# A change to a kernel

A Trainium2 kernel in Tile for eight cores. Each change is traced through the code before it is run; then its result is given, and at the end why.

## The inputs

From the reference program:

~~~python
D_MODEL = 1024
BATCH = 1
SEQ = 512
DEPTH = 1
DEC_BATCH = 1
DEC_SEQ = 1024
PAST_LEN = 128
HEAD_DIM = 64
N_Q_A = 8
N_KV_A = 2
GROUP_A = N_Q_A // N_KV_A
N_HEADS_B = 8
WIDTH_A = N_Q_A * HEAD_DIM
WIDTH_B = N_HEADS_B * HEAD_DIM
MIX_WIDTH = WIDTH_A + WIDTH_B
KV_WIDTH_A = N_KV_A * HEAD_DIM
IN_PROJ_WIDTH = WIDTH_A + 2 * KV_WIDTH_A + 3 * WIDTH_B
Q_BLOCK = 128
GRID_W = 64
ROPE_AXIS_DIM = HEAD_DIM // 2
ROPE_THETA = 10000.0
NA_KH = 8
NA_KW = 16
D_FF = 2816
CONV_W = 3
PLE_DIM = 256
EPS = 1e-6
kernel_name = "hymba_gqa_natten_convffn_ple_encoder"
_drawn_inputs = setup_float32
def setup_float32(seed: int = 0) -> dict:
    key = jax.random.key(0)
    ks = jax.random.split(key, 24)
    f32 = jnp.float32
    def nrm(k, shape, scale):
        return jax.random.normal(k, shape, f32) * scale
    def gain(k, shape):
        return 1.0 + 0.05 * jax.random.normal(k, shape, f32)
    return {
        "x_prompt": nrm(ks[0], (BATCH, SEQ, D_MODEL), 1.0),
        "x_sample": nrm(ks[1], (DEC_BATCH, DEC_SEQ, D_MODEL), 1.0),
        "p_prompt": nrm(ks[2], (DEPTH, BATCH, SEQ, PLE_DIM), 1.0),
        "p_sample": nrm(ks[3], (DEPTH, DEC_BATCH, DEC_SEQ, PLE_DIM), 1.0),
        "attn_norm": gain(ks[4], (DEPTH, D_MODEL)),
        "w_in": nrm(ks[5], (DEPTH, D_MODEL, IN_PROJ_WIDTH), D_MODEL ** -0.5),
        "q_norm_a": gain(ks[6], (DEPTH, HEAD_DIM)),
        "k_norm_a": gain(ks[7], (DEPTH, HEAD_DIM)),
        "rpb_b": nrm(ks[8], (DEPTH, N_HEADS_B, 2 * NA_KH - 1, 2 * NA_KW - 1), 0.1),
        "out_norm_a": gain(ks[9], (DEPTH, WIDTH_A)),
        "out_norm_b": gain(ks[10], (DEPTH, WIDTH_B)),
        "w_out": nrm(ks[11], (DEPTH, MIX_WIDTH, D_MODEL), MIX_WIDTH ** -0.5),
        "ffn_norm": gain(ks[12], (DEPTH, D_MODEL)),
        "w_up": nrm(ks[13], (DEPTH, D_MODEL, 2 * D_FF), D_MODEL ** -0.5),
        "conv_w": nrm(ks[14], (DEPTH, CONV_W, 2 * D_FF), CONV_W ** -0.5),
        "conv_b": nrm(ks[15], (DEPTH, 2 * D_FF), 0.02),
        "w_down": nrm(ks[16], (DEPTH, D_FF, D_MODEL), D_FF ** -0.5),
        "ple_norm": gain(ks[17], (DEPTH, D_MODEL)),
        "w_ple_gate": nrm(ks[18], (DEPTH, D_MODEL, D_MODEL), D_MODEL ** -0.5),
        "w_ple": nrm(ks[19], (DEPTH, PLE_DIM, D_MODEL), PLE_DIM ** -0.5),
        "final_norm": gain(ks[20], (D_MODEL,)),
    }
def setup_float32(seed=0):
    import zlib
    import numpy as np
    out = dict(_drawn_inputs(seed))
    spreads = {}
    factors = {'conv_b': 4.965, 'ple_norm': 21.724}
    for name, (base, spread) in spreads.items():
        noise = np.random.default_rng([zlib.crc32(name.encode()), seed]).standard_normal(out[name].shape)
        drawn = base * np.exp(spread * noise) if base else spread * noise
        out[name] = __import__('jax').numpy.asarray(drawn.astype(out[name].dtype))
    for name, factor in factors.items():
        out[name] = (out[name] * factor).astype(out[name].dtype)
    return out
def setup_inputs():
    return {k: jnp.asarray(v).astype(jnp.bfloat16) for k, v in setup_float32(0).items()}
~~~

## The kernel

This version passes the check below. Parts that the changes do not touch are left out, as marked.

~~~python
import ml_dtypes
import numpy as np
import concourse.bass as bass
from concourse import mybir
AX8 = ("core_a", "core_b", "hbm")
BF = mybir.dt.bfloat16
F32 = mybir.dt.float32
ALU = mybir.AluOpType
ACT = mybir.ActivationFunctionType
AXL = mybir.AxisListType
NEG = -1.0e30
EPS = 1e-6
# ... lines 13 to 15 left out
D = 1024
KC = 8
DFF = 2816
NI = 22
NTOT = 196
# ... lines 21 to 26 left out
def _rope_consts():
    t = np.arange(1024)
    row, col = (t // 64).astype(np.float32), (t % 64).astype(np.float32)
# ... lines 30 to 35 left out
def _mask_consts():
# ... lines 37 to 40 left out
    cs = np.clip(c - 8, 0, 48)
# ... lines 42 to 47 left out
def kernel(tc, ins, outs):
    nc = tc.nc
    pidv = nc.vector.partition_id()
# ... lines 51 to 57 left out
    blk = np.zeros((128, 128))
# ... lines 59 to 62 left out
    cst_d = nc.inline_tensor(bf(np.concatenate([rev, blk, cm, rm], 1)), name="c_misc")
    pad_d = nc.dram_tensor("rpb_pad", [16, 128], BF)
    seqs = [
        dict(nm="s", ntok=1024, NT=8, blk=128, n=130, x=ins["x_sample"], p=ins["p_sample"], out=outs[1]),
        dict(nm="p", ntok=512, NT=4, blk=64, n=66, x=ins["x_prompt"], p=ins["p_prompt"], out=outs[0]),
    ]
    w_in, w_out, w_up, w_down = ins["w_in"], ins["w_out"], ins["w_up"], ins["w_down"]
    with (
        tc.sbuf_pool(name="perm", bufs=1) as perm,
    ):
# ... lines 73 to 81 stand in the diff
        vecs = perm.tile([128, 3, 128], BF, name="vecs")
        vt = perm.tile([128, 3, 128], F32, name="vt")
        nc.vector.memset(ones[:], 1.0)
        epst = perm.tile([128, 1], F32, name="epst")
        nc.vector.memset(epst[:], EPS)
        nc.scalar.preload_act_table_set("natural_log_exp_and_others")
# ... lines 88 to 102 stand in the diff
        def load_wup(g):
            i0, cnt = wup_g[g]
            for hh in range(2):
                c0 = hh * DFF + i0 * 128
                nc.sync.dma_start(out=wup[g][:, :, hh, :], in_=w_up[0, :, c0 : c0 + cnt * 128].rearrange("(k p) c -> p k c", p=128))
        for q in seqs:
            q["pT"] = perm.tile([128, 2, q["blk"]], BF, name="pT" + q["nm"])
        XO = perm.tile([128, KC, NTOT], BF, name="XO")
        RECV = perm.tile([128, 8, NTOT], BF, name="RECV")
        H = perm.tile([128, KC, NTOT], F32, name="H")
        N2 = perm.tile([128, KC, NTOT], BF, name="N2")
        AC = perm.tile([128, NI, NTOT - 2], BF, name="AC")
        seqs[0]["lo"], seqs[1]["lo"] = 0, 130
        def col(k):
            return vt[:, k // 128, k % 128 : k % 128 + 1]
        CW = lambda tap, ch: (tap * 44 + ch) if tap < 2 else (128 + ch)
        CB = lambda ch: 128 + 44 + ch
        GA, GF, GP, GL, GO = 256, 264, 272, 280, 288
        phB_cm = tc.sbuf_pool(name="phB", bufs=1, side="left")
        phB = phB_cm.__enter__()
        phA_cm = tc.sbuf_pool(name="phA", bufs=1, side="right")
        phA = phA_cm.__enter__()
        if True:
            nc.sync.dma_start(out=ident[:], in_=ident_d[:, :])
            win = phA.tile([128, KC, 6, 64], BF, name="win")
# ... lines 128 to 130 left out
            for q in seqs:
                q["xn"] = phA.tile([128, q["NT"], D], BF, name="xn" + q["nm"])
            def load_x(q, t, cnt):
                src = q["x"][0, t * 128 : (t + cnt) * 128, :].rearrange("(t p) d -> p t d", p=128)
                nc.sync.dma_start(out=q["xn"][:, t : t + cnt, :], in_=src)
            def load_vec(nm, r0):
                src = ins[nm]
                src = src[0] if len(src.shape) == 2 else src
# ... lines 139 to 155 left out
            for vn, v0 in (("ffn_norm", GF), ("ple_norm", GP), ("final_norm", GL)):
                src = ins[vn]
                src = src[0] if len(src.shape) == 2 else src
# ... lines 159 to 168 left out
            for ri in range(2):
                src = bass.AP(pad_d, (1 - ri) * 128, [[1, 64], [128, 14], [1, 64]])
# ... lines 171 to 173 left out
            for tap in range(3):
                src = ins["conv_w"][0, tap].rearrange("(r c) -> r c", c=128)
# ... lines 176 to 178 left out
            def vec_T(j, rows):
                pt = ps_tile([128, 128], BF)
                nc.tensor.transpose(pt[:, 0:rows], vecs[0:rows, j, :], ident[0:rows, 0:rows])
                nc.vector.tensor_copy(vt[:, j, 0:rows], pt[:, 0:rows])
# ... lines 183 to 186 left out
            for k in range(KC):
                nc.vector.tensor_scalar(win[:, k], win[:, k], vga[:, k : k + 1], None, ALU.mult)
            nc.vector.tensor_scalar(win[:, :, 1, :], win[:, :, 1, :], 0.125, None, ALU.mult)
            nc.vector.tensor_scalar(gq[:, 0, :], gq[:, 0, :], 0.125, None, ALU.mult)
            gsw = phA.tile([128, 2, 64], BF, name="gsw")
            gv = gq[:].rearrange("p a (b h f) -> p (a b) h f", b=2, h=2)
            gw = gsw[:].rearrange("p a (b h f) -> p (a b) h f", b=2, h=2)
            for hh in range(2):
                nc.vector.tensor_copy(gw[:, :, hh, :], gv[:, :, 1 - hh, :])
            CG = phA.tile([128, 8, 2, 64], BF, name="CG")
            SG = phA.tile([128, 8, 2, 64], BF, name="SG")
# ... lines 198 to 268 stand in the diff
                mp = phB.tile([128, 2], F32, name="mp")
                nc.vector.memset(m4[:], 0.0)
                nc.vector.tensor_reduce(m4[:, 0:2], nb_of["s"][:].rearrange("p t a -> p a t"), AXL.X, ALU.max)
                nc.vector.tensor_reduce(mp[:], nb_of["p"][:].rearrange("p t a -> p a t"), AXL.X, ALU.max)
                nc.vector.tensor_tensor(m4[:, 0:2], m4[:, 0:2], mp[:], ALU.max)
                nc.vector.tensor_reduce(m4[0:15, 2:3], rp[0:15, 48:79], AXL.X, ALU.max, apply_absolute_value=True)
                nc.vector.tensor_copy(mb[:], m4[:])
                pm = ps_tile([1, 3, 128], BF)
                for a in range(3):
                    nc.tensor.transpose(pm[:, a, :], mb[:, a : a + 1], ident[:])
                fl = phB.tile([1, 8], F32, name="fl")
                fi = phB.tile([1, 1], mybir.dt.int32, name="fi")
                nc.vector.tensor_reduce(fl[:, 0:3], pm[:], AXL.X, ALU.max)
                nc.vector.scalar_tensor_tensor(fl[:, 3:4], fl[:, 0:1], 64.0, fl[:, 1:2], ALU.mult, ALU.add)
                nc.vector.tensor_scalar(fl[:, 3:4], fl[:, 3:4], LIMIT * 16.0, None, ALU.is_le)
                nc.vector.tensor_scalar(fl[:, 4:5], fl[:, 2:3], 20.0, None, ALU.is_le)
                nc.vector.tensor_tensor(fl[:, 5:6], fl[:, 3:4], fl[:, 4:5], ALU.mult)
# ... lines 286 to 292 stand in the diff
            TA = phB.tile([128, 6, 128], BF, name="TA")
            TB = phB.tile([128, 6, 128], BF, name="TB")
            def bias_tables():
                for T, ds_ in ((TA, [3, 2, 1, 0, -1, None]), (TB, [None, 1, 0, -1, -2, -3])):
                    st = st_tile([128, 8, 128])
                    for b, d in enumerate(ds_):
# ... lines 299 to 302 left out
                        nc.tensor.matmul(st[:, b, :], lhsT=blk_.rearrange("p a c -> p (a c)"), rhs=revm, start=True, stop=True)
# ... lines 304 to 309 left out
            def to_send(q):
                NT, blk_, n = q["NT"], q["blk"], q["n"]
                oc, send = q["oc"], SEND[:, :, q["lo"] : q["lo"] + n]
                per = 512 // blk_
                for c in range(NT // 4):
                    po = ps_tile([128, 512], BF)
                    for i in range(4):
                        nc.tensor.transpose(po[:, i * 128 : (i + 1) * 128], oc[:, 4 * c + i].rearrange("p a d -> p (a d)"), ident[:])
                    nc.vector.tensor_copy(send[:, c * per : (c + 1) * per, 1 : 1 + blk_], po[:].rearrange("p (b t) -> p b t", t=blk_))
                nc.vector.tensor_copy(send[:, 1:8, 0], send[:, 0:7, blk_])
                nc.vector.tensor_copy(send[:, 0:7, n - 1], send[:, 1:8, 1])
# ... lines 321 to 328 stand in the diff
                        rng.append((0, 4, TA[:, 3 - j : 7 - j] if j >= 2 else TB[:, 2 - j : 6 - j]))
                    elif j < 4:
                        rng.append((0, j + 3, TA[:, 3 - j : 6]))
                    else:
                        rng.append((j - 2, 8, TB[:, 0 : 10 - j]))
                def a_pair(c, j):
                    st = st_tile([128, 2, 512])
                    for u in range(2):
                        nc.tensor.matmul(st[:, u, :], lhsT=QK[0:64, 1, (j + u) * 128 : (j + u + 1) * 128], rhs=QK[0:64, 0, c * 512 : (c + 1) * 512], start=True, stop=True)
                    nc.scalar.activation(PA[c][:, j : j + 2, :], st[:], ACT.Exp)
                def b_keys(j):
                    i0, i1, tab = rng[j]
                    w = (i1 - i0) * 128
                    st = st_tile([128, 1024])
# ... lines 343 to 351 left out
                def pv_a(c):
                    acc = ps_tile([128, 4, 65])
                    for i in range(4):
                        for j in range(NT):
                            nc.tensor.matmul(acc[:, i, :], lhsT=PA[c][:, j, i * 128 : (i + 1) * 128], rhs=V[:, j, 0, :], start=j == 0, stop=j == NT - 1)
                    norm_out(acc, 4 * c, 0)
                def pv_b(c):
                    acc = ps_tile([128, 4, 65])
                    for i in range(4 * c, 4 * c + 4):
                        js = [j for j in range(NT) if rng[j][0] <= i < rng[j][1]]
                        for j in js:
                            o = (i - rng[j][0]) * 128
                            nc.tensor.matmul(acc[:, i - 4 * c, :], lhsT=PB[:, j, o : o + 128], rhs=V[:, j, 1, :], start=j == js[0], stop=j == js[-1])
                    norm_out(acc, 4 * c, 1)
                if NT == 8:
# ... lines 367 to 396 stand in the diff
                    st = st_tile([128, ntok])
                    for c0 in range(0, ntok, 512):
                        nc.tensor.matmul(st[:, c0 : c0 + 512], lhsT=QK[0:64, 0, i * 128 : (i + 1) * 128], rhs=QK[0:64, 1, c0 : c0 + 512], start=True, stop=True)
                    nc.vector.tensor_reduce(NM[:, i, 64:65], st[:], AXL.X, ALU.max, negate=True)
                def b_tile(i):
                    r0 = 2 * i
                    if ntok == 512 or r0 <= 2:
# ... lines 404 to 410 left out
                    st = st_tile([128, w])
                    for c0 in range(0, w, 512):
                        c1 = min(c0 + 512, w)
# ... lines 414 to 425 stand in the diff
                        nc.scalar.copy(PT[:, 0:np_, :], pt[:, 0:np_, :])
                    acc = ps_tile([128, 64])
                    for j in range(np_):
                        nc.tensor.matmul(acc[:], lhsT=PT[:, j, :], rhs=V[:, p0 + j, 1, 0:64], start=j == 0, stop=j == np_ - 1)
                    rc = phB.tile([128, 1], F32, tag="rcB", bufs=3, name="rcB")
                    nc.vector.reciprocal(rc[:], smB[:, i : i + 1])
                    nc.scalar.activation(oc[:, i, 1, :], acc[:], ACT.Copy, scale=rc[:])
                for c in range(NT // 4):
                    for i in range(4 * c, 4 * c + 4):
                        s_a(i)
                    pm = ps_tile([128, 512], BF)
                    for i in range(4):
                        nc.tensor.transpose(pm[:, i * 128 : (i + 1) * 128], NM[:, 4 * c + i, :], ident[:])
# ... lines 439 to 445 stand in the diff
                            nc.tensor.matmul(st[:, u, :], lhsT=K2[:, (j + u) * 128 : (j + u + 1) * 128], rhs=Q2[:, c * 512 : (c + 1) * 512], start=True, stop=True)
                        nc.scalar.activation(PA[:, j : j + 2, :], st[:], ACT.Exp)
                    for i in range(4 * c + 2, 4 * c + 4):
                        b_tile(i)
                    acc = ps_tile([128, 4, 65])
                    for i in range(4):
                        for j in range(NT):
                            nc.tensor.matmul(acc[:, i, :], lhsT=PA[:, j, i * 128 : (i + 1) * 128], rhs=V[:, j, 0, :], start=j == 0, stop=j == NT - 1)
# ... lines 454 to 476 stand in the diff
            for g in range(1, 5):
                wup.append(phR.tile([128, KC, 2, wup_g[g][1] * 128], BF, name=f"wup{g}"))
# ... lines 479 to 488 stand in the diff
                    to_send(q)
            with tc.collective(replica_groups=GROUPS, shared_outs=[RECV[:]], sems=1) as cc:
                (sem,) = cc.sems
                inc = cc.remote_dma_broadcast_einops(RECV[:], SEND[:], remote_sem=sem, rearrange="R p S n -> S p R n")
                cc.wait_inc(sem, inc, acquire=[RECV[:]])
            phB_cm.__exit__(None, None, None)
            phL_cm = tc.sbuf_pool(name="phL", bufs=1, side="left", reuse_waits="tile")
            phL = phL_cm.__enter__()
            psum_cm.__exit__(None, None, None)
# ... lines 498 to 534 stand in the diff
                nc.vector.tensor_tensor(sq[:], RECV[:], RECV[:], ALU.mult)
# ... lines 536 to 557 stand in the diff
                        nc.tensor.matmul(st[:, hh, 0:n], lhsT=wup[g][:, k, hh, io * 128 : (io + 1) * 128], rhs=N2[:, k, lo : lo + n], start=k == 0, stop=k == KC - 1)
                for hh in range(2):
                    ch = hh * NI + i
                    tt = perm.tile([128, 194], BF, tag=f"cv{hh}", bufs=3, name="cv")[:, 0 : n - 2]
                    nc.scalar.activation(tt, st[:, hh, 1 : n - 1], ACT.Identity, scale=col(CW(1, ch)), bias=col(CB(ch)))
                    res.append(tt)
                for tap, o in ((0, 0), (2, 2)):
                    for hh in range(2):
                        tt = res[hh]
                        nc.vector.scalar_tensor_tensor(tt, st[:, hh, o : o + n - 2], col(CW(tap, hh * NI + i)), tt, ALU.mult, ALU.add)
                gg = perm.tile([128, 194], BF, tag="gg", bufs=3, name="gg")[:, 0 : n - 2]
# ... lines 569 to 628 stand in the diff
            phR_cm.__exit__(None, None, None)
            phL_cm.__exit__(None, None, None)
~~~

## The check

Each version is built for the chip and then run in the instruction-level simulator with its race detector on. The run must end, and the outputs must be finite and agree with the reference within bounds. A version can fail by a data race, a semaphore race, a deadlock, NaN or inf, wrong values, a read of memory that it has not written, or a refusal by the build. The simulator fills memory that was never written with NaN and refuses most reads of bytes that still belong to an earlier tile. Tile gives a tile its slot at its first write; tiles of one tag take their slots in the order in which the code first writes them, while other ready work may be reordered; a deadlock over slots is found when the kernel is built.

## Change 1, to the kernel above

~~~diff
--- before.py
+++ after.py
@@ -73,9 +73,9 @@
         psum_cm = tc.psum_pool(name="psum", bufs=1)
         psum = psum_cm.__enter__()
         def ps_tile(shape, dt=F32):
-            return psum.tile(shape, dt, tag="ps", bufs=4, name="ps")
+            return psum.tile(shape, dt, tag="ps", bufs=2, name="ps")
         def st_tile(shape, dt=F32):
-            return psum.tile(shape, dt, tag="st", bufs=2, name="st")
+            return psum.tile(shape, dt, tag="st", bufs=3, name="st")
         ident = perm.tile([128, 128], BF, name="ident")
         ones = perm.tile([128, 128], BF, name="ones")
         cst = perm.tile([128, 330], BF, name="cst")
@@ -88,15 +88,6 @@
         def act_rsqrt(out, in_, denom):
             nc.scalar.activation(out, in_, ACT.Ln, scale=1.0 / denom, bias=epst[:])
             nc.scalar.activation(out, out, ACT.Exp, scale=-0.5)
-        def dve_rsqrt(pool, out, x, shape, tag):
-            t = pool.tile(shape, F32, tag=tag, bufs=1, name="rst")
-            oi, xi = out.bitcast(mybir.dt.int32), x.bitcast(mybir.dt.int32)
-            nc.vector.tensor_scalar(oi, xi, 1, None, ALU.arith_shift_right)
-            nc.vector.tensor_scalar(oi, oi, -1.0, float(0x5F3759DF), ALU.mult, ALU.add)
-            for _ in range(2):
-                nc.vector.scalar_tensor_tensor(t[:], out, -0.5, out, ALU.mult, ALU.mult)
-                nc.vector.tensor_tensor(t[:], t[:], x, ALU.mult)
-                nc.vector.scalar_tensor_tensor(out, t[:], 1.5, out, ALU.add, ALU.mult)
         wout = perm.tile([128, 8, D], BF, tag="wout", name="wout")
         wup_g = [(g * 4, min(4, NI - g * 4)) for g in range(6)]
         wup = [perm.tile([128, KC, 2, cnt * 128], BF, name=f"wup{g}") for g, (i0, cnt) in enumerate(wup_g[:1])]
@@ -198,71 +189,83 @@
             for a in range(2):
                 nc.vector.tensor_tensor(CG[:, :, a, :], rope[:, 0], gq[:, a : a + 1, :].to_broadcast([128, 8, 64]), ALU.mult)
                 nc.vector.tensor_tensor(SG[:, :, a, :], rope[:, 1], gsw[:, a : a + 1, :].to_broadcast([128, 8, 64]), ALU.mult)
-            def phase1_proj(q):
+            nb_of = {}
+            def proj_tiles(q):
                 NT, ntok, nm = q["NT"], q["ntok"], q["nm"]
-                xT = phA.tile([128, KC, ntok + 2], BF, name="xT" + nm)
-                q["xT"] = xT
-                nc.gpsimd.memset(xT[:, :, 0:1], 0.0)
-                nc.gpsimd.memset(xT[:, :, ntok + 1 : ntok + 2], 0.0)
-                qk = phA.tile([128, NT, 2, 2, 64], BF, name="qk" + nm)
-                V = phB.tile([128, NT, 2, 65], BF, name="V" + nm)
-                q["V"] = V
-                nc.gpsimd.memset(V[:, :, :, 64:65], 1.0)
-                QK = phB.tile([128, 2, ntok], BF, name="QK" + nm)
-                q["QK"] = QK
-                nb = phB.tile([128, NT, 2], F32, name="nb" + nm)
-                nb_of[nm] = nb
-                ssx = phA.tile([128, NT], F32, name="ssx" + nm)
-                rx = phA.tile([128, NT], F32, name="rx" + nm)
-                def trans(t):
-                    xt = q["xn"][:, t, :]
-                    pt = psum.tile([128, KC, 128], BF, tag="st", bufs=2, name="pt")
-                    for k in range(KC):
-                        nc.tensor.transpose(pt[:, k, :], xt[:, k * 128 : (k + 1) * 128], ident[:])
-                    nc.vector.tensor_copy(xT[:, :, 1 + t * 128 : 1 + (t + 1) * 128], pt[:])
-                    junk = phA.tile([128, D], BF, tag="junk", bufs=1, name="junk")
-                    nc.scalar.activation(junk[:], xt, ACT.Square, accum_out=ssx[:, t : t + 1])
-                    act_rsqrt(rx[:, t : t + 1], ssx[:, t : t + 1], D)
-                trans(0)
-                for t in range(NT):
-                    if t + 1 < NT:
-                        trans(t + 1)
-                    pp = ps_tile([128, 6, 64])
-                    for k in range(KC):
-                        nc.tensor.matmul(pp[:], lhsT=xT[:, k, 1 + t * 128 : 1 + (t + 1) * 128], rhs=win[:, k], start=k == 0, stop=k == KC - 1)
-                    nc.vector.tensor_scalar(qk[:, t], pp[:, 0:4, :], rx[:, t : t + 1], None, ALU.mult)
-                    nc.scalar.activation(V[:, t, :, 0:64], pp[:, 4:6, :], ACT.Copy, scale=rx[:, t : t + 1])
-                    if t % 4 == 3:
-                        g0 = t - 3
-                        raw = qk[:, g0 : t + 1, :, 0, :].rearrange("p t a d -> p (t a) d")
-                        cgv = CG[:, g0 : t + 1].rearrange("p t a d -> p (t a) d")
-                        sq = phA.tile([128, 8, 64], BF, tag="rsq", bufs=2, name="sq")
-                        t1 = phA.tile([128, 8, 64], BF, tag="rt1", bufs=2, name="t1")
-                        t2 = phA.tile([128, 8, 64], BF, tag="rt2", bufs=2, name="t2")
-                        rs = phA.tile([128, 8], F32, tag="rrs", bufs=2, name="rs")
-                        nc.vector.tensor_tensor(sq[:], raw, raw, ALU.mult)
-                        nc.vector.tensor_reduce(rs[:], sq[:], AXL.X, ALU.add)
-                        act_rsqrt(rs[:], rs[:], 64)
-                        nc.vector.tensor_tensor(t1[:], raw, cgv, ALU.mult)
-                        for a in range(2):
-                            rv = qk[:, g0 : t + 1, a, 0, :].rearrange("p t (b h f) -> p t b h f", b=2, h=2)
-                            sv = SG[:, g0 : t + 1, a, :].rearrange("p t (b h f) -> p t b h f", b=2, h=2)
-                            ov = t2[:].rearrange("p (t a) (b h f) -> p t a b h f", a=2, b=2, h=2)[:, :, a]
-                            for hh in range(2):
-                                nc.vector.tensor_tensor(ov[:, :, :, hh, :], rv[:, :, :, 1 - hh, :], sv[:, :, :, hh, :], ALU.mult)
-                        nc.vector.tensor_tensor(t1[:], t1[:], t2[:], ALU.add)
-                        nc.vector.tensor_tensor(raw, t1[:], rs[:].unsqueeze(2).to_broadcast([128, 8, 64]), ALU.mult)
-                        pq = ps_tile([128, 2, 512], BF)
-                        for a in range(2):
-                            for j in range(4):
-                                nc.tensor.transpose(pq[:, a, j * 128 : (j + 1) * 128], qk[:, g0 + j, a].rearrange("p a d -> p (a d)"), ident[:])
-                        cs = slice(g0 * 128, (t + 1) * 128)
-                        nc.vector.tensor_copy(QK[:, :, cs], pq[:])
-                        rb = qk[:, g0 : t + 1, :, 1, :].rearrange("p t a d -> p (t a) d")
-                        sb = phA.tile([128, 8, 64], BF, tag="rsq", bufs=2, name="sqb")
-                        nc.gpsimd.tensor_tensor(sb[:], rb, rb, ALU.mult)
-                        nc.vector.tensor_reduce(nb[:, g0 : t + 1, :].rearrange("p t a -> p (t a)"), sb[:], AXL.X, ALU.add)
-                nc.vector.tensor_copy(XO[:, :, q["lo"] : q["lo"] + q["n"]], xT[:, :, bass.ds(pidv * q["blk"], q["n"])])
+                q["xT"] = phA.tile([128, KC, ntok + 2], BF, name="xT" + nm)
+                nc.gpsimd.memset(q["xT"][:, :, 0:1], 0.0)
+                nc.gpsimd.memset(q["xT"][:, :, ntok + 1 : ntok + 2], 0.0)
+                q["qk"] = phA.tile([128, NT, 2, 2, 64], BF, name="qk" + nm)
+                q["V"] = phB.tile([128, NT, 2, 65], BF, name="V" + nm)
+                nc.gpsimd.memset(q["V"][:, :, :, 64:65], 1.0)
+                q["QK"] = phB.tile([128, 2, ntok], BF, name="QK" + nm)
+                nb_of[nm] = phB.tile([128, NT, 2], F32, name="nb" + nm)
+                q["ssx"] = phA.tile([128, NT], F32, name="ssx" + nm)
+                q["rx"] = phA.tile([128, NT], F32, name="rx" + nm)
+            def trans(q, t, on_act):
+                xt, xT, ssx, rx = q["xn"][:, t, :], q["xT"], q["ssx"], q["rx"]
+                pt = psum.tile([128, KC, 128], BF, tag="st", bufs=3, name="pt")
+                for k in range(KC):
+                    nc.tensor.transpose(pt[:, k, :], xt[:, k * 128 : (k + 1) * 128], ident[:])
+                dst = xT[:, :, 1 + t * 128 : 1 + (t + 1) * 128]
+                if on_act:
+                    nc.scalar.copy(dst, pt[:])
+                else:
+                    nc.vector.tensor_copy(dst, pt[:])
+                junk = phA.tile([128, D], BF, tag="junk", bufs=1, name="junk")
+                nc.scalar.activation(junk[:], xt, ACT.Square, accum_out=ssx[:, t : t + 1])
+                act_rsqrt(rx[:, t : t + 1], ssx[:, t : t + 1], D)
+            def project(q, t):
+                xT, rx = q["xT"], q["rx"]
+                pp = ps_tile([128, 6, 64])
+                for k in range(KC):
+                    nc.tensor.matmul(pp[:], lhsT=xT[:, k, 1 + t * 128 : 1 + (t + 1) * 128], rhs=win[:, k], start=k == 0, stop=k == KC - 1)
+                nc.vector.tensor_scalar(q["qk"][:, t], pp[:, 0:4, :], rx[:, t : t + 1], None, ALU.mult)
+                nc.scalar.activation(q["V"][:, t, :, 0:64], pp[:, 4:6, :], ACT.Copy, scale=rx[:, t : t + 1])
+            def rope_group(q, g0):
+                qk, QK, nb = q["qk"], q["QK"], nb_of[q["nm"]]
+                t = g0 + 3
+                raw = qk[:, g0 : t + 1, :, 0, :].rearrange("p t a d -> p (t a) d")
+                cgv = CG[:, g0 : t + 1].rearrange("p t a d -> p (t a) d")
+                sq = phA.tile([128, 16, 64], BF, tag="rsq", bufs=1, name="sq")
+                t1 = phA.tile([128, 8, 64], BF, tag="rt1", bufs=2, name="t1")
+                t2 = phA.tile([128, 8, 64], BF, tag="rt2", bufs=2, name="t2")
+                rs = phA.tile([128, 8], F32, tag="rrs", bufs=2, name="rs")
+                sv = sq[:].rearrange("p (t a b) d -> p t a b d", a=2, b=2)
+                for half in range(2):
+                    hs = slice(g0 + 2 * half, g0 + 2 * half + 2)
+                    nc.gpsimd.tensor_tensor(sv[:, 2 * half : 2 * half + 2], qk[:, hs], qk[:, hs], ALU.mult)
+                nc.vector.tensor_reduce(rs[:], sv[:, :, :, 0, :].rearrange("p t a d -> p (t a) d"), AXL.X, ALU.add)
+                nc.vector.tensor_reduce(nb[:, g0 : t + 1, :].rearrange("p t a -> p (t a)"), sv[:, :, :, 1, :].rearrange("p t a d -> p (t a) d"), AXL.X, ALU.add)
+                act_rsqrt(rs[:], rs[:], 64)
+                nc.vector.tensor_tensor(t1[:], raw, cgv, ALU.mult)
+                for a in range(2):
+                    rv = qk[:, g0 : t + 1, a, 0, :].rearrange("p t (b h f) -> p t b h f", b=2, h=2)
+                    gv_ = SG[:, g0 : t + 1, a, :].rearrange("p t (b h f) -> p t b h f", b=2, h=2)
+                    ov = t2[:].rearrange("p (t a) (b h f) -> p t a b h f", a=2, b=2, h=2)[:, :, a]
+                    for hh in range(2):
+                        nc.vector.tensor_tensor(ov[:, :, :, hh, :], rv[:, :, :, 1 - hh, :], gv_[:, :, :, hh, :], ALU.mult)
+                nc.vector.tensor_tensor(t1[:], t1[:], t2[:], ALU.add)
+                nc.vector.tensor_tensor(raw, t1[:], rs[:].unsqueeze(2).to_broadcast([128, 8, 64]), ALU.mult)
+                pq = ps_tile([128, 2, 512], BF)
+                for a in range(2):
+                    for j in range(4):
+                        nc.tensor.transpose(pq[:, a, j * 128 : (j + 1) * 128], qk[:, g0 + j, a].rearrange("p a d -> p (a d)"), ident[:])
+                nc.vector.tensor_copy(QK[:, :, g0 * 128 : (t + 1) * 128], pq[:])
+            def project_all():
+                tiles = [(q, t) for q in seqs for t in range(q["NT"])]
+                for q in seqs:
+                    proj_tiles(q)
+                for u in range(2):
+                    trans(*tiles[u], False)
+                for u, (q, t) in enumerate(tiles):
+                    if u + 2 < len(tiles):
+                        trans(*tiles[u + 2], u % 3 == 2)
+                    project(q, t)
+                    if u in (4, 8):
+                        rope_group(seqs[0], u - 4)
+                    if u == 11:
+                        rope_group(seqs[1], 0)
             def flag_of():
                 m4 = phB.tile([128, 4], F32, name="m4")
                 mb = phB.tile([128, 4], BF, name="mb")
@@ -286,7 +289,6 @@
                 nc.vector.tensor_tensor(fi[:], fl[:, 5:6], safeA[0:1, 2:3], ALU.mult)
                 return nc.values_load(fi[0:1, 0:1], engines=ENGS, min_val=0, max_val=1)
             safeA = phB.tile([128, 4], F32, name="safeA")
-            nb_of = {}
             nc.vector.tensor_reduce(safeA[:, 0:2], gq[:], AXL.X, ALU.max, apply_absolute_value=True)
             nc.vector.scalar_tensor_tensor(safeA[:, 2:3], safeA[:, 0:1], 64.0, safeA[:, 1:2], ALU.mult, ALU.mult)
             nc.vector.tensor_scalar(safeA[:, 2:3], safeA[:, 2:3], LIMIT, None, ALU.is_le)
@@ -321,8 +323,8 @@
             def attn_fast(q):
                 NT, ntok, nm = q["NT"], q["ntok"], q["nm"]
                 QK, V, oc = q["QK"], q["V"], q["oc"]
-                PA = [phB.tile([128, NT, 512], BF, tag="PA", bufs=2, name="PA") for c in range(NT // 4)]
-                PB = phB.tile([128, NT, NT // 4 * 384 if NT == 8 else 512], BF, tag="PBf", bufs=1, name="PBf")
+                PA = [phB.tile([128, NT, 512], BF, tag="PA" + nm, bufs=NT // 4, name="PA") for c in range(NT // 4)]
+                PB = phB.tile([128, NT, 768 if NT == 8 else 512], BF, tag="PB" + nm, bufs=1, name="PBf")
                 rng = []
                 for j in range(NT):
                     if NT == 4:
@@ -367,30 +369,32 @@
                     for j in range(4):
                         a_pair(0, 2 * j)
                         b_keys(j)
-                    pv_a(0)
                     for j in range(4, 8):
                         b_keys(j)
                         a_pair(1, 2 * j - 8)
-                    pv_b(0)
-                    pv_b(1)
-                    pv_a(1)
                 else:
                     for j in range(4):
                         b_keys(j)
                         if j % 2 == 0:
                             a_pair(0, j)
-                    pv_b(0)
-                    pv_a(0)
+                def values():
+                    for c in range(NT // 4):
+                        pv_a(c)
+                        pv_b(c)
+                return values
             def attn_safe(q):
                 NT, ntok, nm = q["NT"], q["ntok"], q["nm"]
                 QK, V, oc = q["QK"], q["V"], q["oc"]
-                Q2 = phB.tile([65, ntok], BF, tag="Q2", bufs=1, name="Q2")
-                K2 = phB.tile([65, ntok], BF, tag="K2", bufs=1, name="K2")
+                scr = phB.tile([128, NT, 768], BF, tag="PBs", bufs=1, name="scr") if NT == 8 else phB.tile([128, 8, 768], BF, tag="PBs", bufs=1, name="scr")
+                scr = scr[:].rearrange("p a b -> p (a b)")
+                Q2, K2 = scr[0:65, 0:ntok], scr[0:65, 1024 : 1024 + ntok]
+                NM = scr[:, 2048 : 2048 + NT * 128].rearrange("p (t d) -> p t d", d=128)
+                PBb = [scr[:, 3072 + 640 * z : 3712 + 640 * z] for z in range(2)]
+                PTb = [scr[:, 4352 + 640 * z : 4992 + 640 * z].rearrange("p (j d) -> p j d", d=128) for z in range(2)]
                 nc.vector.memset(K2[64:65, :], 1.0)
                 nc.vector.tensor_copy(Q2[0:64, :], QK[0:64, 0, :])
                 nc.vector.tensor_copy(K2[0:64, :], QK[0:64, 1, :])
-                NM = phB.tile([128, NT, 128], BF, tag="NM", bufs=1, name="NM")
-                nc.vector.memset(NM[:], 0.0)
+                nc.vector.memset(NM, 0.0)
                 nmB = phB.tile([128, NT], F32, tag="nmB", bufs=1, name="nmB")
                 smB = phB.tile([128, NT], F32, tag="smB", bufs=1, name="smB")
                 def s_a(i):
@@ -414,12 +418,12 @@
                         nc.tensor.matmul(st[:, c0:c1], lhsT=revm, rhs=tab[:, c0:c1], start=True, stop=False)
                         nc.tensor.matmul(st[:, c0:c1], lhsT=QK[64:128, 0, i * 128 : (i + 1) * 128], rhs=QK[64:128, 1, p0 * 128 + c0 : p0 * 128 + c1], start=False, stop=True)
                     nc.vector.tensor_reduce(nmB[:, i : i + 1], st[:], AXL.X, ALU.max, negate=True)
-                    P = phB.tile([128, 640], BF, tag="PB", bufs=2, name="PB")
+                    P = PBb[i % 2]
                     nc.scalar.activation(P[:, 0:w], st[:], ACT.Exp, bias=nmB[:, i : i + 1], accum_out=smB[:, i : i + 1])
                     pt = ps_tile([128, 5, 128], BF)
                     for j in range(np_):
                         nc.tensor.transpose(pt[:, j, :], P[:, j * 128 : (j + 1) * 128], ident[:])
-                    PT = phB.tile([128, 5, 128], BF, tag="PBT", bufs=2, name="PBT")
+                    PT = PTb[i % 2]
                     if i % 2 == 0:
                         nc.vector.tensor_copy(PT[:, 0:np_, :], pt[:, 0:np_, :])
                     else:
@@ -439,7 +443,7 @@
                     nc.vector.tensor_copy(Q2[64:65, c * 512 : (c + 1) * 512], pm[64:65, :])
                     for i in range(4 * c, 4 * c + 2):
                         b_tile(i)
-                    PA = phB.tile([128, NT, 512], BF, tag="PA", bufs=2, name="PA")
+                    PA = phB.tile([128, NT, 512], BF, tag="PA" + nm, bufs=NT // 4, name="PA")
                     for j in range(0, NT, 2):
                         st = st_tile([128, 2, 512])
                         for u in range(2):
@@ -454,23 +458,17 @@
                     rc = phB.tile([128, 4], F32, tag="rcA", bufs=3, name="rcA")
                     nc.vector.reciprocal(rc[:], acc[:, :, 64])
                     nc.vector.tensor_tensor(oc[:, 4 * c : 4 * c + 4, 0, :], acc[:, :, 0:64], rc[:].unsqueeze(2).to_broadcast([128, 4, 64]), ALU.mult)
-            phase1_proj(seqs[0])
-            phase1_proj(seqs[1])
+            project_all()
             bias_tables()
             safe = flag_of()
             for hh in range(2):
                 nc.sync.dma_start(out=wout[hh * 64 : hh * 64 + 64], in_=w_out[0, hh * 512 : hh * 512 + 512, :].rearrange("(r p) c -> p r c", p=64))
             load_wup(0)
-            vec_T(0, 88)
-            vec_T(1, 88)
-            vec_T(2, 40)
+            pr = perm.tile([128, 4, 256], BF, tag="yt", name="pr")
+            for z, q in enumerate(seqs):
+                nc.sync.dma_start(out=pr[0 : q["blk"], z], in_=q["p"][0, 0])
             for q in seqs:
-                pr = phA.tile([128, 256], BF, name="pr" + q["nm"])
-                nc.sync.dma_start(out=pr[0 : q["blk"]], in_=q["p"][0, 0])
-                pt = ps_tile([128, 2, 128], BF)
-                for k in range(2):
-                    nc.tensor.transpose(pt[:, k, 0 : q["blk"]], pr[0 : q["blk"], k * 128 : (k + 1) * 128], ident[0 : q["blk"], 0 : q["blk"]])
-                nc.vector.tensor_copy(q["pT"][:], pt[:, :, 0 : q["blk"]])
+                nc.vector.tensor_copy(XO[:, :, q["lo"] : q["lo"] + q["n"]], q["xT"][:, :, bass.ds(pidv * q["blk"], q["n"])])
             phA_cm.__exit__(None, None, None)
             phR_cm = tc.sbuf_pool(name="phR", bufs=1, side="right", reuse_waits="tile")
             phR = phR_cm.__enter__()
@@ -479,10 +477,10 @@
                 load_wup(g)
             wple = phR.tile([128, 2, D], BF, name="wple")
             nc.sync.dma_start(out=wple[:], in_=ins["w_ple"][0].rearrange("(k p) c -> p k c", p=128))
-            attn_fast(seqs[0])
-            to_send(seqs[0])
-            attn_fast(seqs[1])
-            to_send(seqs[1])
+            values = [attn_fast(q) for q in seqs]
+            for q, fn in zip(seqs, values):
+                fn()
+                to_send(q)
             with tc.If(safe < 1, preferred_fallthrough_block=True):
                 for q in seqs:
                     attn_safe(q)
@@ -498,37 +496,35 @@
             psum2_cm = tc.psum_pool(name="psum2", bufs=1, reuse_waits="tile")
             psum2 = psum2_cm.__enter__()
             def ps_tile(shape, dt=F32):
-                return psum2.tile(shape, dt, tag="pb", bufs=8, name="pb")
+                return psum2.tile(shape, dt, tag="pb", bufs=4, name="pb")
+            def pp_tile(shape, dt=F32):
+                return psum2.tile(shape, dt, tag="pp", bufs=4, name="pp")
+            def vec_T(j, rows):
+                pt = pp_tile([128, 128], BF)
+                nc.tensor.transpose(pt[:, 0:rows], vecs[0:rows, j, :], ident[0:rows, 0:rows])
+                nc.vector.tensor_copy(vt[:, j, 0:rows], pt[:, 0:rows])
+            vec_T(2, 40)
+            for k in range(KC):
+                nc.vector.tensor_scalar(wout[:, k, :], wout[:, k, :], col(GO + k), None, ALU.mult)
+            vec_T(0, 88)
+            vec_T(1, 88)
+            for z, q in enumerate(seqs):
+                pt = pp_tile([128, 2, 128], BF)
+                for k in range(2):
+                    nc.tensor.transpose(pt[:, k, 0 : q["blk"]], pr[0 : q["blk"], z, k * 128 : (k + 1) * 128], ident[0 : q["blk"], 0 : q["blk"]])
+                nc.vector.tensor_copy(q["pT"][:], pt[:, :, 0 : q["blk"]])
             wup.append(phL.tile([128, KC, 2, wup_g[5][1] * 128], BF, name="wup5"))
             nc.vector.tensor_copy(wup[5][:, 0, :, 0], RECV[:, 0, 0:2])
             load_wup(5)
             wdn = [phL.tile([128, cnt, D], BF, name=f"wdn{g}") for g, (i0, cnt) in enumerate(wup_g)]
             for g, (i0, cnt) in enumerate(wup_g):
                 nc.sync.dma_start(out=wdn[g][:], in_=w_down[0, i0 * 128 : (i0 + cnt) * 128, :].rearrange("(i p) c -> p i c", p=128))
-            def rsqrt_of(q, ps, n, denom, via_act):
-                r = perm.tile([128, n], F32, tag="nr" + q["nm"], bufs=1, name="nr")
-                if via_act:
-                    act_rsqrt(r[:], ps[:], denom)
-                else:
-                    x = perm.tile([128, n], F32, tag="nx" + q["nm"], bufs=1, name="nx")
-                    nc.vector.tensor_scalar(x[:], ps[:], 1.0 / denom, EPS, ALU.mult, ALU.add)
-                    dve_rsqrt(perm, r[:], x[:], [128, n], "nt" + q["nm"])
-                return r
-            def sq_tile(q, n):
-                return RECV[:, :, q["lo"] : q["lo"] + n]
-            def scaled(q, out, src, r, g0):
-                for k in range(KC):
-                    nc.vector.scalar_tensor_tensor(out[:, k, :], src[:, k, :], col(g0 + k), r[:], ALU.mult, ALU.mult)
-                return out
-            def nrm_tile(q, n):
-                return N2[:, :, q["lo"] : q["lo"] + n]
             def ones_sum(pn, sq, m, lag=2):
                 if m >= lag:
                     nc.tensor.matmul(pn, lhsT=ones[:], rhs=sq[:, m - lag, :], start=m == lag, stop=False)
                 if m == KC - 1:
                     for k in range(KC - lag, KC):
                         nc.tensor.matmul(pn, lhsT=ones[:], rhs=sq[:, k, :], start=False, stop=k == KC - 1)
-            both = dict(nm="a", n=NTOT)
             def stage_out():
                 n = NTOT
                 sq = N2
@@ -536,22 +532,32 @@
                 ps = ps_tile([128, n])
                 for k in range(KC):
                     nc.tensor.matmul(ps[:], lhsT=blkm, rhs=sq[:, k, :], start=k == 0, stop=k == KC - 1)
-                r = rsqrt_of(both, ps, n, 512, True)
-                scaled(both, RECV, RECV, r, GO)
+                r = perm.tile([128, n], F32, tag="nr", bufs=2, name="nr")
+                act_rsqrt(r[:], ps[:], 512)
+                for k in range(KC):
+                    eng = nc.gpsimd if k >= 6 else nc.vector
+                    eng.tensor_tensor(RECV[:, k, :], RECV[:, k, :], r[:], ALU.mult)
                 sq = AC[:].rearrange("p a b -> p (a b)")[:, 0 : KC * n].rearrange("p (k n) -> p k n", n=n)
-                pn = ps_tile([128, n])
+                pn = pp_tile([128, n])
                 for m in range(KC):
-                    ps = ps_tile([128, n])
+                    ps = pp_tile([128, n]) if m % 2 else ps_tile([128, n])
                     for k in range(KC):
                         nc.tensor.matmul(ps[:], lhsT=wout[:, k, m * 128 : (m + 1) * 128], rhs=RECV[:, k, :], start=k == 0, stop=k == KC - 1)
                     nc.vector.tensor_tensor(H[:, m, :], ps[:], XO[:, m, :], ALU.add)
                     nc.scalar.activation(sq[:, m, :], H[:, m, :], ACT.Square)
+                    if m >= 6:
+                        nc.scalar.activation(N2[:, m, :], H[:, m, :], ACT.Copy, scale=col(GF + m))
                     ones_sum(pn[:], sq, m)
-                r = rsqrt_of(both, pn, n, D, True)
-                scaled(both, N2, H, r, GF)
+                r = perm.tile([128, n], F32, tag="nr", bufs=2, name="nr")
+                act_rsqrt(r[:], pn[:], D)
+                for k in range(KC):
+                    if k >= 6:
+                        nc.gpsimd.tensor_tensor(N2[:, k, :], N2[:, k, :], r[:], ALU.mult)
+                    else:
+                        nc.vector.scalar_tensor_tensor(N2[:, k, :], H[:, k, :], col(GF + k), r[:], ALU.mult, ALU.mult)
             def ffn(i, lo, n):
                 g, io = i // 4, i % 4
-                st = ps_tile([128, 2, 256])
+                st = ps_tile([128, 2, 256]) if i % 2 else pp_tile([128, 2, 256])
                 res = []
                 for hh in range(2):
                     for k in range(KC):
@@ -569,60 +575,78 @@
                 nc.scalar.activation(gg, res[1], ACT.Gelu_apprx_tanh)
                 nc.gpsimd.tensor_tensor(AC[:, i, lo : lo + n - 2], res[0], gg, ALU.mult)
             def stage_end(q):
-                nm, n, m_ = q["nm"], q["n"], q["blk"]
-                lo, wg = q["lo"], wgt["w"]
+                nm, n, m_, lo = q["nm"], q["n"], q["blk"], q["lo"]
                 act = AC[:, :, lo : lo + m_]
                 h2 = H[:, :, lo + 1 : lo + 1 + m_]
-                def square(sq, m):
+                hb = N2[:, :, lo : lo + m_]
+                sq = RECV[:, :, lo : lo + m_]
+                tile_ = ps_tile if nm == "s" else pp_tile
+                def square(m):
                     if nm == "s":
                         nc.gpsimd.tensor_tensor(sq[:, m, :], h2[:, m, :], h2[:, m, :], ALU.mult)
                     else:
                         nc.scalar.activation(sq[:, m, :], h2[:, m, :], ACT.Square)
-                sq = sq_tile(q, m_)
-                pn = ps_tile([128, m_])
+                def gained(m, g):
+                    if nm == "s":
+                        nc.scalar.activation(hb[:, m, :], h2[:, m, :], ACT.Copy, scale=col(g + m))
+                    else:
+                        nc.vector.tensor_scalar(hb[:, m, :], h2[:, m, :], col(g + m), None, ALU.mult)
+                pn = tile_([128, m_])
                 for m in range(KC):
-                    ps = ps_tile([128, m_])
+                    ps = tile_([128, m_])
                     for i in range(NI):
                         nc.tensor.matmul(ps[:], lhsT=wdn[i // 4][:, i % 4, m * 128 : (m + 1) * 128], rhs=act[:, i, :], start=i == 0, stop=i == NI - 1)
                     nc.vector.tensor_tensor(h2[:, m, :], ps[:], h2[:, m, :], ALU.add)
-                    square(sq, m)
+                    gained(m, GP)
+                    square(m)
                     ones_sum(pn[:], sq, m)
-                r = rsqrt_of(q, pn, m_, D, False)
-                n3 = scaled(q, nrm_tile(q, m_), h2, r, GP)
-                sq = sq_tile(q, m_)
-                pn = ps_tile([128, m_])
+                r = perm.tile([128, m_], F32, tag="nr" + nm, bufs=1, name="nr")
+                act_rsqrt(r[:], pn[:], D)
+                pn = tile_([128, 1])
+                pt = tile_([128, KC, 128], BF)
+                for m0 in range(0, KC, 2):
+                    ps = tile_([128, 2, 2, m_])
+                    for u in range(2):
+                        m = m0 + u
+                        for k in range(KC):
+                            nc.tensor.matmul(ps[:, 0, u, :], lhsT=wg[:, k, m * 128 : (m + 1) * 128], rhs=hb[:, k, :], start=k == 0, stop=k == KC - 1)
+                        for k in range(2):
+                            nc.tensor.matmul(ps[:, 1, u, :], lhsT=wple[:, k, m * 128 : (m + 1) * 128], rhs=q["pT"][:, k, :], start=k == 0, stop=k == 1)
+                    gt = perm.tile([128, 2, m_], F32, tag="gt" + nm, bufs=2, name="gt")
+                    nc.vector.tensor_tensor(gt[:], ps[:, 0], r[:].unsqueeze(1).to_broadcast([128, 2, m_]), ALU.mult)
+                    nc.scalar.activation(gt[:], gt[:], ACT.Exp, scale=-1.0)
+                    nc.vector.tensor_scalar(gt[:], gt[:], 1.0, None, ALU.add)
+                    nc.vector.tensor_tensor(gt[:], ps[:, 1], gt[:], ALU.divide)
+                    nc.vector.tensor_tensor(h2[:, m0 : m0 + 2, :], gt[:], h2[:, m0 : m0 + 2, :], ALU.add)
                 for m in range(KC):
-                    ps = ps_tile([128, 2, 256])
-                    for k in range(KC):
-                        nc.tensor.matmul(ps[:, 0, 0:m_], lhsT=wg[:, k, m * 128 : (m + 1) * 128], rhs=n3[:, k, :], start=k == 0, stop=k == KC - 1)
-                    for k in range(2):
-                        nc.tensor.matmul(ps[:, 1, 0:m_], lhsT=wple[:, k, m * 128 : (m + 1) * 128], rhs=q["pT"][:, k, :], start=k == 0, stop=k == 1)
-                    gt = perm.tile([128, m_], F32, tag="gt" + nm, bufs=2, name="gt")
-                    nc.scalar.activation(gt[:], ps[:, 0, 0:m_], ACT.Tanh, scale=0.5)
-                    nc.vector.scalar_tensor_tensor(gt[:], gt[:], 1.0, ps[:, 1, 0:m_], ALU.add, ALU.mult)
-                    nc.vector.scalar_tensor_tensor(h2[:, m, :], gt[:], 0.5, h2[:, m, :], ALU.mult, ALU.add)
-                    square(sq, m)
-                    ones_sum(pn[:], sq, m)
-                r = rsqrt_of(q, pn, m_, D, False)
-                y = scaled(q, nrm_tile(q, m_), h2, r, GL)
-                pt = ps_tile([128, KC, 128], BF)
-                for k in range(KC):
-                    nc.tensor.transpose(pt[0:m_, k, :], y[:, k, :], ident[:])
-                yt = perm.tile([128, D], BF, tag="yt", name="yt")
-                nc.scalar.copy(yt[0:m_, :], pt[0:m_].rearrange("p k c -> p (k c)"))
+                    hb2 = perm.tile([128, m_], BF, tag="hb" + nm, bufs=3, name="hb")
+                    sq2 = perm.tile([128, m_], BF, tag="sq" + nm, bufs=3, name="sq")
+                    if nm == "s":
+                        nc.scalar.activation(hb2[:], h2[:, m, :], ACT.Copy, scale=col(GL + m))
+                        nc.gpsimd.tensor_tensor(sq2[:], h2[:, m, :], h2[:, m, :], ALU.mult)
+                    else:
+                        nc.vector.tensor_scalar(hb2[:], h2[:, m, :], col(GL + m), None, ALU.mult)
+                        nc.scalar.activation(sq2[:], h2[:, m, :], ACT.Square)
+                    nc.tensor.transpose(pt[0:m_, m, :], hb2[:], ident[:])
+                    nc.tensor.matmul(pn[0:m_, :], lhsT=sq2[:], rhs=ones[:, 0:1], start=m == 0, stop=m == KC - 1)
+                r2 = perm.tile([128, 1], F32, tag="r2" + nm, bufs=1, name="r2")
+                nc.scalar.activation(r2[0:m_], pn[0:m_], ACT.Ln, scale=1.0 / D, bias=epst[0:m_])
+                nc.scalar.activation(r2[0:m_], r2[0:m_], ACT.Exp, scale=-0.5)
+                yt = perm.tile([128, D], BF, tag="yt" if nm == "s" else "ytp", name="yt")
+                nc.vector.tensor_scalar(yt[0:m_, 0:640], pt[0:m_, 0:5].rearrange("p k c -> p (k c)"), r2[0:m_], None, ALU.mult)
+                nc.scalar.activation(yt[0:m_, 640:1024], pt[0:m_, 5:8].rearrange("p k c -> p (k c)"), ACT.Copy, scale=r2[0:m_])
                 ya = nc.dram_tensor("ya" + nm, [8, m_, D], BF)
                 with tc.collective(replica_groups=GROUPS, shared_outs=[ya[:, :, :]], sems=1) as cc:
                     (sem,) = cc.sems
                     inc = cc.remote_dma_broadcast_einops(ya[:, :, :], yt[0:m_, :], remote_sem=sem, repeat="R p f -> S R p f")
                     cc.wait_inc(sem, inc, acquire=[ya[:, :, :]])
                 nc.sync.dma_start(out=q["out"][0], in_=ya[:, :, :].rearrange("r p c -> (r p) c"))
-            wgt = {}
             stage_out()
             wg = perm.tile([128, KC, D], BF, tag="wout", name="wg")
             nc.sync.dma_start(out=wg[:], in_=ins["w_ple_gate"][0].rearrange("(k p) c -> p k c", p=128))
-            wgt["w"] = wg
             for i in range(NI):
                 ffn(i, 0, NTOT)
+            nc.scalar.preload_act_table_set("natural_log_exp_and_others")
             stage_end(seqs[0])
             stage_end(seqs[1])
             psum2_cm.__exit__(None, None, None)
~~~

### Trace

1. The hunks in order.
- PSUM tags: `ps` goes from 4 to 2 slots, `st` from 2 to 3.
- `dve_rsqrt` goes.
- `phase1_proj` becomes `proj_tiles`, `trans`, `project`, `rope_group` and `project_all`. `rsq` is now one [128,16,64] tile, squared on `nc.gpsimd`.
- `nb_of` moves up.
- `attn_fast` gets tags `PA`+nm and `PB`+nm and returns `values`. `attn_safe` carves its scratch from tag `PBs`.
- `vec_T` and the `pT` transposes move to after `psum2` opens. `pr` takes tag `yt` in `perm`, and the `XO` copies move behind `project_all`.
- `psum2` is split into `pb` and `pp`, 4 slots each.
- `GO` is folded into `wout`, and `stage_out` shares work with `nc.gpsimd`.
- `stage_end` defers its norm factor, replaces Tanh by Exp, add and divide, and normalises after the transposes.

2. PSUM space. The largest `st` tile is [128,2,512] F32, 4096 B, two banks. Three slots take 6 banks. `ps` tiles reach 2048 B ([128,2,512] BF), so two slots take 2 banks. 6 + 2 = 8 banks, exactly the PSUM. In `psum2`, [128,2,2,128] F32 is 4·128·4 = 2048 B and `pt` is 8·128·2 = 2048 B, so 4 + 4 banks.

3. Projection order. `trans` runs for tiles 0 and 1, then u=0 writes tile 2 and projects tile 0. At u=4, `rope_group(seqs[0], 0)` needs tiles 0 to 3, all projected. At u=8 it needs tiles 4 to 7. At u=11, `rope_group(seqs[1], 0)` follows `project` of the prompt's tile 3, the last one. All `rx` columns are written by `trans` before `project` reads them.

4. Does the merged square use values that RoPE has overwritten? `sv` views 16 rows as (t=4, a=2, b=2). The two GpSimd multiplies cover t 0–1 and 2–3. They precede in code `nc.vector.tensor_tensor(raw, t1[:], ...)`, and Tile orders that write after them. `sv[:, :, :, 0, :]` feeds `rs`, and index 1 feeds `nb`, matching the old `raw` and `rb`. Both operands are SBUF, legal for GpSimd. No fault there.

5. Can two `ps` slots lock up? In the projection each `pp` is read by VectorE and ScalarE and released, and each `pq` by one copy. In `values`, each `acc` is finished by `norm_out`, whose body is left out, before the next is written. In `attn_safe` at most one `pt` or `acc` is live per step. No cycle appears.

6. Attention storage. `PAs` has 2 slots for c=0 and 1, `PAp` has 1. The closures keep their own `rng`, `PB` and `V`, since each call makes its own scope. In the safe branch `scr` holds 6144 columns: Q2 0–1023, K2 1024–2047, NM 2048–3071, PBb 3072–4351, PTb 4352–5631. They are disjoint, and both shapes under `PBs` are [128,8,768]. Gone are Q2, K2, NM, PB and PBT, 11264 B; new are `PAp` and `PBp`, 4096 B each, so phB does not grow.

7. Moved reads. `pr` is loaded on rows `0 : q["blk"]` and transposed on those rows only. `yt` of "s" shares the slot and comes after those transposes. `xT` is still open when `XO` is copied, before `phA_cm.__exit__`. `vec_T(2, 40)` fills columns 256 to 295 of `vt`, covering GO=288 to 295 before `col(GO + k)`. Scaling `wout[:, k, :]` by partition equals scaling row (k, p) of `RECV`, since that row index is contracted. Closed.

8. `stage_out`. `sq = N2` is read by the block-mask matmuls before `N2[:, 6:8]` is written by ScalarE at m=6 and 7. GpSimd then multiplies those columns by `r`, all in SBUF. `pn` is first written at m=2 and keeps one `pp` slot while odd m rotate through the rest. That moves along.

9. `stage_end` accumulation. In `ps` four groups share a bank, but each closes before the next one's start, and a start clears bits, not data (the Trainium skill's PSUM page). `pn` [m_,1] and `pt` are separate tiles, so separate banks; the transposes between its matmuls do not clear its bits. First writes run ps, pn, ps..., then `pt` and the new `pn`; four slots suffice because the first `pn` is released by `act_rsqrt`. VectorE and ScalarE both read `pt`; Tile serialises two engines on one bank.

10. New operands. `tensor_tensor(gt, ps[:, 1], gt, ALU.divide)` takes one PSUM input and one SBUF input, within the rule of at most one tensor input from PSUM. `r[:].unsqueeze(1)` matches [128,2,m_]. `hb` carries GP without `r`; `r` is per token and multiplies the product, so the algebra agrees.

11. The gate's range. The old line was `ACT.Tanh, scale=0.5`, which is bounded. The new lines are
`nc.scalar.activation(gt[:], gt[:], ACT.Exp, scale=-1.0)` and `tensor_scalar(gt, gt, 1.0, None, ALU.add)`.
Can `Exp` leave F32? `gt` holds the gate logit x = Σ n·GP·w. The normalised rows have rms 1. `ple_norm` is about 1 times the factor 21.724. `w_ple_gate` has scale 1024^-0.5. So x has a standard deviation of about 21.7. F32 exp overflows above about 88.7, so x below −88.7 suffices, which is 4.08 deviations. The one-sided tail there is about 2.2e-5. The logits number 1024·(1024 + 512) = 1,572,864, giving about 35 such elements over the cores. Nothing clamps `gt` before or after `Exp`.

12. What follows from it? exp(+90) is about 1.2e39, past F32's 3.4e38, so `gt` holds inf; inf + 1 is inf. `ps[:, 1] / inf` is 0, the right limit of the sigmoid, so the output would probably stay finite. The inf nevertheless stands in an SBUF tile written by an instruction, on the way to the output. The Trainium skill says exp overflows far positive and gives no finite clamp for it.

13. The Exp uses in the norms. `act_rsqrt` takes Exp of −0.5·Ln of a positive mean plus EPS, bounded. `yt`'s `r2` works the same on rows 0 to m_. These stay finite.

14. Weighing. No ordering, space or legality fault was found; the riskiest shared slots (`PBs`, `yt`) close on Tile's releases. The one fault met is the unbounded `Exp` of the gate, near certain on these inputs whatever the schedule. The forecast is an inf on the way; the remaining doubt is whether an inf that the division removes is counted.

Verdict before the run: it produces NaN or inf (chance of passing: 24 in 100).

### Result

The version produced NaN or inf.

~~~text
concourse.bass_interp.WorkerFailure: Worker process crashed during simulation: 1 (exit code 1), 2 (exit code 1), 3 (exit code 1), 4 (exit code 1), 5 (exit code 1), 6 (exit code 1), 7 (exit code 1), 8 (exit code 1)
Worker 1 raised NotImplementedError: DVE TensorTensor wait:S[DVE_88]>=323 out=[dt.float32@gt_2484_set:[[256, 128], [1, 256]]] in=[dt.float32@pb_2463_set+256:[[512, 128], [1, 256]], dt.float32@gt_2484_set:[[256, 128], [1, 256]]] op=AluOpType.divide  update:S[DVE_88]++1 layer=timed_kernel: divide has no VectorE implementation on trn2 (neuron-cc rejects it); use GpSimd
(The other workers' errors are in this exception's `raised`, and on stderr.)
~~~

## Trying a fix

The result is headed NaN or inf, but the message names no such value. Worker 1 stopped in a `DVE TensorTensor` with `op=AluOpType.divide`, which has no VectorE implementation on trn2. Its input `pb_2463_set+256` with row 512 is `ps[:, 1]` of the [128,2,2,128] tile in `stage_end` of "s"; the other input and the output, 256 wide, are `gt`. So the change's line with `ALU.divide` set it off. Step 10 checked its operands, not its operation. The GpSimd that the message proposes cannot read PSUM, so this repair supplies a VectorE reciprocal of `gt` and a multiply. Just before it, `Exp` with `scale=-1.0` overflows F32 for logits below about -88.7, as step 11 counted; a floor of -80 keeps it finite. No other printed line divides.

~~~diff
--- before.py
+++ after.py
@@ -615,7 +615,9 @@
                     gt = perm.tile([128, 2, m_], F32, tag="gt" + nm, bufs=2, name="gt")
                     nc.vector.tensor_tensor(gt[:], ps[:, 0], r[:].unsqueeze(1).to_broadcast([128, 2, m_]), ALU.mult)
+                    nc.vector.tensor_scalar(gt[:], gt[:], -80.0, None, ALU.max)
                     nc.scalar.activation(gt[:], gt[:], ACT.Exp, scale=-1.0)
                     nc.vector.tensor_scalar(gt[:], gt[:], 1.0, None, ALU.add)
-                    nc.vector.tensor_tensor(gt[:], ps[:, 1], gt[:], ALU.divide)
+                    nc.vector.reciprocal(gt[:], gt[:])
+                    nc.vector.tensor_tensor(gt[:], ps[:, 1], gt[:], ALU.mult)
                     nc.vector.tensor_tensor(h2[:, m0 : m0 + 2, :], gt[:], h2[:, m0 : m0 + 2, :], ALU.add)
                 for m in range(KC):
~~~

`reciprocal` already runs on VectorE elsewhere in the kernel, and the multiply keeps one PSUM and one SBUF input. With the floor, `Exp` is at most about 5.5e34 and its reciprocal about 1.8e-35, both normal in F32; a gate that small adds nothing visible. No tile or slot is added. What remains is code after the first divide that the run never reached: the late transposes, `pn[0:m_, :]`, `r2` and the two broadcasts. Those read sound. Chance of passing: 84 in 100.

The patched version passed the check.

The run confirms that reciprocal and multiply replace the refused divide. It does not test the floor of -80 alone, so neither its need nor an inf in the failing run is proven. The patch cures the fault and keeps the paired gate tiles and the Exp form. It gives up the single divide and adds two VectorE instructions per pair. No further place needs mending. The repair did not have to take this form, as the try says: the bounded Tanh gate has no divide. The patched version was not run on a chip.

## Why change 1 failed

The deciding rule comes from the message: VectorE on trn2 has no divide as a tensor-tensor operation. The refusal depends on the opcode, not on the data. Before the change the gate used `ACT.Tanh` with `scale=0.5` and then only `ALU.add` and `ALU.mult` on VectorE, so it needed no divide, and Tanh is bounded.

A chip is affected too: per the message neuron-cc rejects the instruction, so the failing version would not compile. Were the divide accepted, an inf in `gt` would only give a gated term of 0.

The trace in hindsight. The forecast of a failure held, but by a cause that the printed message does not name. Steps 11 and 12 decided it, by the Exp overflow. That arithmetic holds (88.7 / 21.7 is about 4.08 deviations, and 1,572,864 × 2.2e-5 is about 35), yet no printed error shows an inf.

Step 14 is false: "No ordering, space or legality fault was found"; `ALU.divide` on VectorE is refused.

Step 9 is false in one order: "First writes run ps, pn, ps..."; `ones_sum` first writes `pn` at m=2, after three `ps` tiles. The slots suffice all the same: a deadlock over slots is found at build, and the patched version, with the same tiles, passed.

Step 5 left the unprinted body of `norm_out` open.

To carry over. When a change puts a new ALU operation on VectorE, check that the operation exists there, apart from whether its operands are legal. When Tanh is replaced by Exp, work out the largest exponent from the inputs' scale factors.
